# A change to a kernel

A Trainium2 kernel in raw Bass. Each change is traced through the code before it is run; then its result is given, and at the end why.

## The inputs

From the reference program:

~~~python
D_MODEL = 1024
BATCH = 1
SEQ = 512
DEPTH = 1
GRID_W = 64
CTX_LEN = 256
N_HEADS_NA = 8
HEAD_DIM_NA = 64
WIN_H = 8
WIN_W = 16
NA_QCOLS = 16
NA_KCOLS = 32
N_HEADS_MLA = 8
MLA_Q_RANK = 768
MLA_KV_RANK = 256
MLA_NOPE_DIM = 64
MLA_ROPE_DIM = 32
MLA_V_DIM = 64
D_FF = 2816
ROPE_BASE = 10000.0
RMS_EPS = 1e-6
ATTN_QBLOCK = 128
N_MOD = 9
HALF_STEP = 0.5
NA_WIDTH = N_HEADS_NA * HEAD_DIM_NA
MLA_QK_DIM = MLA_NOPE_DIM + MLA_ROPE_DIM
IN_SPLITS = (NA_WIDTH, 2 * NA_WIDTH, 3 * NA_WIDTH, 3 * NA_WIDTH + MLA_Q_RANK,
             3 * NA_WIDTH + MLA_Q_RANK + MLA_KV_RANK,
             3 * NA_WIDTH + MLA_Q_RANK + MLA_KV_RANK + MLA_ROPE_DIM)
IN_COLS = IN_SPLITS[-1] + 2 * D_MODEL
PLE_DIM = 256
ML_HEADS = 4
ML_DQK = 128
ML_DV = 256
ML_CONV = 4
ML_CHUNK = 64
SW_Q_HEADS = 16
SW_KV_HEADS = 4
SW_HEAD_DIM = 64
SW_WINDOW = 128
D_FF_2 = 4 * D_MODEL
EPS = 1e-6
ML_QK_W = ML_HEADS * ML_DQK
ML_V_W = ML_HEADS * ML_DV
SW_Q_W = SW_Q_HEADS * SW_HEAD_DIM
def setup_inputs(seed=0):
    out = dict(first_inputs(seed))
    for name, value in second_inputs(seed + 1).items():
        if name != "x":
            out[name + "_2"] = value
    return out
def setup_inputs(seed=0):
    import zlib
    import numpy as np
    out = dict(_drawn_inputs(seed))
    spreads = {}
    factors = {'norm_g': 4.601,
     'b_gate': 3.954,
     'g_q_lora': 8.0,
     'g_kv_lora': 8.0,
     'rpb': 8.0,
     'mlstm_norm_g_2': 4.099,
     'sinks_2': 36.306,
     'norm_ple_g_2': 35.088}
    for name, (base, spread) in spreads.items():
        noise = np.random.default_rng([zlib.crc32(name.encode()), seed]).standard_normal(out[name].shape)
        drawn = base * np.exp(spread * noise) if base else spread * noise
        out[name] = jnp.asarray(drawn.astype(out[name].dtype))
    for name, factor in factors.items():
        out[name] = (out[name] * factor).astype(out[name].dtype)
    return out
~~~

## The kernel

This version passes the check below. Parts that the changes do not touch are left out, as marked.

~~~python
from contextlib import ExitStack
import numpy as np
import concourse.bass as bass
from concourse import mybir
F32 = mybir.dt.float32
ALU = mybir.AluOpType
ACT = mybir.ActivationFunctionType
AX = mybir.AxisListType
P = 128
D = 1024
KC = D // P
S = 512
CTX = 256
T = S + CTX
# ... lines 15 to 18 left out
N_BLK, Q_COLS, K_COLS, WIN_W = 4, 16, 32, 16
K_START = [min(max(j * Q_COLS - WIN_W // 2, 0), GRID_W - K_COLS) for j in range(N_BLK)]
NA_HEADS, NA_D = 8, 64
ML_Q_RANK, ML_KV_RANK, NOPE, ROPE, V_D = 768, 256, 64, 32, 64
QK_D = NOPE + ROPE
# ... lines 24 to 32 left out
UNITS = [
    ("up1", FF, UNIT), ("down1", 16, 11 * P),
    ("proj", 10, UNIT), ("kr", 1, KC * QK_D), ("uq", 4, 2 * QR * QK_D), ("ukv_k", 1, NA_HEADS * KVR * NOPE),
# ... lines 36 to 45 left out
STREAM = [
# ... lines 47 to 52 left out
    ("ukv_k", "ukv_k", 0, 1, NA_HEADS * KVR * NOPE), ("ukv_v", "ukv_v", 0, 1, KVR * 512),
# ... lines 54 to 166 left out
CONST, N_CONST = _places([("ident", P), ("ones", P), ("rot", QK_D), ("cos", S), ("sin", S), ("select", 4 * P),
                          ("na_mask", N_BLK * K_COLS), ("sw_mask", 2 * P), ("causal", P)])
# ... lines 169 to 179 left out
def build(nc, xT, cB, w_ada, params, consts, weights, rpb, pT, out):
    with ExitStack() as ctx:
# ... lines 182 to 185 left out
        def view(t, at, a, b):
            return t[:, at:at + a * b].rearrange("p (a b) -> p a b", a=a)
        bank = ctx.enter_context(nc.psum_tensor("banks", [P, 8, 512], F32))
# ... lines 189 to 193 left out
        tmp_t = sb("scratch_b", 2 * T)
# ... lines 195 to 197 left out
        bias_t = sb("rpb_rows", NA_HEADS * GRID_H * BIAS_W)
        BIAS = bias_t[:, :].rearrange("p (h a w) -> p h a w", h=NA_HEADS, a=GRID_H)
# ... lines 200 to 202 left out
        stat = sb("stat", 64)
# ... lines 204 to 209 left out
        TMP = view(tmp_t, 0, 2, T)
        SCALE_ROWS = ((0, 3), (3, 6), (6, 8))
        SQ5 = view(sq_t, 0, 3, S)
        TMP5 = view(tmp_t, 0, 3, S)
        MODS = mods_t[:, :].rearrange("p (m c) -> p m c", c=2)
        COEF = coef_t[:, :].rearrange("p (g k c) -> p g k c", g=6, c=2)
        PE2 = view(p_sb, 0, 2, S)
        CS = view(bias_t, 0, 2, D)
        def context_square(k):
            return sq_t[:, k * CTX:(k + 1) * CTX] if k < 6 else tmp_t[:, S + (k - 6) * CTX:S + (k - 5) * CTX]
        ADA_HEAD = view(big, 0, 2 * KC, D)
        ADA_ROW = [bias_t[:, 2 * D:3 * D], p_sb[:, :]]
        def par(name, i=0, n=1, rows=P):
            return prm[0:rows, PARAM[name] + i:PARAM[name] + i + n]
        def con(name, i, n, rows=P):
            return cst[0:rows, CONST[name] + i:CONST[name] + i + n]
        ident, ones = con("ident", 0, P), con("ones", 0, P)
        eps = par("eps")
        HID = view(big, 0, PHASE1, T)
        HR1 = [HID, view(big, PHASE1 * T, PHASE1, T)]
        QA = view(big, 0, 4, S)
        KA = view(big, 2048, 4, T)
        V_TOKENS = [view(big, 19712, 2, S), PE2]
        CQ = view(big, 10240, QR, S)
        CKV = view(big, 13312, KVR, T)
        KR = big[:, 14848:14848 + T]
        VN = view(big, 5120, 10, 512)
        KM = view(big, 2048, NA_HEADS, T)
        OM = view(big, 8192, 4, S)
        QM = view(big, 15616, NA_HEADS, S)
        VM = view(big, 10240, 6, 512)
        NA_ROWS = view(big, 15616, 6, 512)
        NA_TURNED = view(big, 18688, 4, 512)
        NA_BIAS = view(p_sb, 0, 2, 512)
# ... lines 244 to 249 stand in the diff
        def head_of(u):
            return 2 * (u // 8) + u % 2, u // 2 % 4
        PM = view(big, 13312, 3, T)
        MR1 = view(big, 2048, KC, S)
        OUT_SQ, NB_SQ = view(big, 8192, KC, HALF), view(big, 10240, KC, HALF)
        HR = [view(big, 0, PHASE, S), view(big, 4096, PHASE, S)]
        HT = [view(big, 8192, 3, 4 * HALF), view(big, 11264, 2, 4 * HALF)]
        TH = view(big, 13312, 3, 4 * HALF)
        MERGE1_TMPS = [bias_t[:, 1536 + 256 * i:1792 + 256 * i] for i in range(6)]
        MERGE2_TMPS = [big[:, 19472 + 256 * i:19728 + 256 * i] for i in range(4)] + [bm_t[:, 0:256], bm_t[:, 256:512]]
        GATES = [sq_t[:, 0:1024], tmp_t[:, 0:1024]]
        IN_PLACE = (0, 1, 4, 5, 6, 7, 10, 11)
        SUMS_AT = {4: (big, 12288, 4), 5: (bias_t, 0, 4), 6: (big, 6144, 2), 7: (big, 10240, 2)}
        def row_sum(buffer, rows, i, p, n=1):
            if buffer in (10, 11) and i == 0:
                return rows[:, 2 * p:2 * (p + n):2, THIRDS:T]
            if buffer in IN_PLACE and i == 0:
                return rows[:, 2 * p:2 * (p + n):2, HALF:S]
            if buffer in (9, 10, 11):
                if buffer == 9:
                    t, at = (cst, 2 * P) if i == 0 else (big, 12672 + (i - 1) * 4 * THIRDS)
                else:
                    t, at = (big, 9216 + 3 * (i - 1) * THIRDS) if buffer == 10 else (big, 12672 + 2 * (i - 1) * THIRDS)
                return t[:, at + p * THIRDS:at + (p + n) * THIRDS].rearrange("p (k t) -> p k t", k=n)
            if buffer == 3:
                return (H if i < 2 else X)[:, i % 2 * 4 + p:i % 2 * 4 + p + n, S:T]
            if buffer == 8:
                if i > 1:
                    return X[:, i % 2 * 4 + p:i % 2 * 4 + p + n, S:T]
                t, at = (tmp_t, i * 4 * HALF + p * HALF) if i == 0 or p < 2 else (bm_t, (p - 2) * HALF)
# ... lines 280 to 286 left out
            elif buffer == 1 and i == 3:
                t, at = (sq_t, 2 * S) if p < 2 else (tmp_t, 2 * S)
# ... lines 289 to 295 left out
        SQA, SQB = sq_t[:, 0:2 * S], tmp_t[:, 0:2 * S]
# ... lines 297 to 327 left out
        def tmps(v):
            s = v % 2
            if v < V_FFN1:
                t = (sq_t, tmp_t)[s]
# ... lines 332 to 350 left out
        MINUS_M = [rs[:, 0:S], bm_t[:, :]]
        NUM_SQ = view(big, 19472, 2, S)
        landed = [sem(f"weights_landed_{i}") for i in range(RING)]
        unit_begun = sem("unit_begun")
        inputs_landed, rpb_landed, stored = sem("inputs_landed"), sem("rpb_landed"), sem("output_stored")
        consts_landed, gates_landed = sem("consts_landed"), sem("late_gates_landed")
        half_landed = [sem("tokens_landed_0"), sem("tokens_landed_1")]
        N_LOADS = 2
        dve_c, act_c = sem("dve_chain"), sem("act_chain")
        def stages(count, name, *signals):
            shared = {s: sem(f"{name}_{s}") for s in signals}
            return [dict(shared, base=i * KC, turn=i) for i in range(count)]
        def st(name, *signals):
            return stages(1, name, *signals)[0]
        ada = st("ada", "c_landed", "c_ctx_landed", "silu", "landed0", "landed1", "landed2", "landed3", "landed4", "pair_landed0", "pair_landed1", "done", "got")
        p_landed = sem("p_landed")
        up1 = st("up1", "done", "act", "free")
        out1 = st("sublayer", "done", "free", "sq", "sq_used")
        out1s = [dict(out1, base=i * KC) for i in range(2)]
        out2 = st("add", "done")
        n0 = st("norm_0", "sq", "sq_used", "root", "scaled", "ready")
        na, nb = (st(f"norm_{n}", "y_root", "xnew", "sq", "sq_used", "root", "scaled", "ready") for n in ("a", "b"))
        nas = [dict(na, base=i * KC, turn=i) for i in range(2)]
        na_context = dict(na, base=2 * KC, turn=2)
        nbs = [dict(nb, base=i * KC, turn=i) for i in range(2)]
        late = st("norm_late", "xnew", "sq", "sq_used", "root", "ready", "y_root")
        nmix = [dict(late, base=i * KC, turn=i, scaled_before=i * KC) for i in range(2)]
        nmlp = [dict(late, base=(2 + i) * KC, turn=2 + i, scaled_before=(2 + i) * KC) for i in range(2)]
        nple = dict(late, turn=4, scaled_before=4 * KC)
# ... lines 380 to 386 stand in the diff
        gen = st("mla_gen", "kr", "kr_roped", "q", "qc", "rot4", "rot", "q_roped", "k", "kc", "v", "vc")
        mrg1, mrg2 = stages(2, "merge", "gate", "free")
        ple = st("ple", "done", "gate", "free")
        conv = st("conv", "raw", "mixed", "ready")
        prj2 = st("proj2", "done", "act", "dve")
        gate = st("gates", "pre", "exp", "lf", "soft", "rows", "cols", "ready")
        ml = st("mlstm", "bcast", "minus_m", "diag", "e", "s", "w", "used", "acc", "num", "sq", "ssq", "total", "root", "head")
        og = st("ogate", "done", "act", "gate", "free")
        sums, sums_c, prod = sem("weight_sums"), sem("weight_sums_chain"), sem("fast_products")
        snap, c11, took = sem("first_copied"), sem("c11_taken"), sem("products_taken")
        silued, hid, hts = sem("second_gate"), sem("hidden_done"), sem("row_sums")
        first_done, first_act = sem("first_unit_done"), sem("first_unit_act")
        sq1, sq2, sq3 = (dict(sq, turn=2 * i, done_before=9 * i, added_before=5 * i)
                         for i, sq in enumerate(stages(3, "squares", "done", "added", "used")))
        SQUARES_AFTER = {1: (0,), 2: (1, 2), 3: (3, 4), 4: (5, 6), 5: (7,)}
        SQUARES_LATER = {3: (0, 1), 4: (2, 3, 4), 5: (5, 6, 7)}
        PLE_BANK = (1, 3, 4, 5)
        MIX_SUM = 7
        MIX_SQ, MIX_Y_SQ = view(big, 4096, KC, HALF), view(big, 6144, KC, HALF)
        EMB = view(cst, 2 * P, 4, S)
        EMB_BANK = (3 * (V_FFN3 % 2) + 1, 3 * (V_FFN3 % 2) + 2, 5 - 3 * (V_FFN3 % 2), 7)
        FIRST2 = (V_UP2[2] + 1) % 2
        HALVED_BANK, HALVED1_BANK = ((3 * (vs[0] % 2) + 2, 3 * (vs[1] % 2) + 2, 3 * (vs[0] % 2), 3 * (vs[0] % 2) + 1)
                                     for vs in (HALVED, HALVED1))
        def first2_bank(f, w):
            return 3 * FIRST2 + w if f == 0 else 6 + w
        def first2_rows(f):
            at = 5 * FIRST2 * HALF + f * S
            return bias_t[:, at:at + S]
# ... lines 416 to 425 left out
        def q_blocks(b):
            dst = QA[:, b, :].rearrange("p (j r c) -> p r j c", j=N_BLK, r=GRID_H)
            return dst, bank[:, Q_BANK[b], :].rearrange("p (r j c) -> p r j c", r=GRID_H, j=N_BLK)
# ... lines 429 to 432 left out
        N_WINDOW_LOADS = 2 * N_BLK * 4
# ... lines 434 to 437 left out
        def context_rows(b):
            if 4 <= b < 6:
                return VN[:, 2 * N_BLK:, (b - 4) * 256:(b - 3) * 256]
# ... lines 441 to 471 left out
        def _(sp):
# ... lines 473 to 501 left out
            for name, part, first_unit, count, floats in STREAM:
                n, whole = SEQ[name], 0
                if isinstance(first_unit, tuple):
                    for o in range(count):
                        load_pair(n + o, part, o + sum(first_unit[3:]), *first_unit[0:3])
                    continue
                unit = BASE[part] + first_unit
                if name == "kr":
                    sp.wait_ge(took, 5 * V_PROJ[2])
                    sp.wait_ge(c11, copied_upto(V_PROJ[2] - 1))
                    for j in range(N_BLK):
                        for r in range(4):
                            for c in range(2):
                                sp.dma_start(*window_values(j, r, c)).then_inc(vn_landed, 16)
# ... lines 516 to 544 left out
        def _(pe):
# ... lines 546 to 748 left out
            def transposed(at, rows):
                return nc.tensor.transpose(at, rows, ident)
            def attention(g, units, scores, pieces, turn, values, s_freed, t_banks, o_banks, per_out, together,
# ... lines 752 to 756 left out
                for i in range(units + 3):
# ... lines 758 to 763 left out
                    if 2 <= i < units + 2:
                        u = i - 2
                        pe.wait_ge(g["norm"], u + 1)
# ... lines 767 to 773 left out
                    if i >= 3 and (i - 3) % together == together - 1:
# ... lines 775 to 777 left out
                        if u % per_out == together - 1 and out >= o_banks:
                            pe.wait_ge(g["oc"], out - o_banks + 1)
                        values(u).then_inc(g["pv"], 1)
# ... lines 781 to 821 left out
            turn_over(6, tmp_t)
            pe.wait_ge(inputs_landed, 16 * N_LOADS)
            norm_sums(n0, BOTH[0:1], (6,))
            turn_over(5, tmp_t)
# ... lines 826 to 912 left out
            last.then_inc(proj["done"], 1)
            pe.wait_ge(c11, copied_upto(V_LATER - 1))
            pe.wait_ge(took, 5 * V_LATER)
            pe.wait_ge(proj["act"], 2 + contexts_upto(9))
            def lora_sums():
                pe.wait_ge(proj["act"], 2 + contexts_upto(9) + 1)
                pe.wait_ge(lora["sq_used"], QR + 2)
                nc.tensor.matmul(bank[:, 4, :], ones, SQ[:, 0, 0:S], start=True, stop=True)
                nc.tensor.matmul(bank[:, 5, 0:CTX], ones, SQ[:, 0, S:T], start=True,
                                 stop=True).then_inc(lora["sq_used"], 1)
            def na_scores(u):
                h, j = head_of(u)
                e = NA_D * (h % 2)
                b = NA_S[u % 4]
                q = QA[e:e + NA_D, h // 2, j * P:(j + 1) * P]
                return [lambda: nc.tensor.matmul(bank[:, b, 0:256].rearrange("p (r w) -> p r w", w=K_COLS), q,
                                                 grid_cols(KA[e:e + NA_D, h // 2, 0:S], K_START[j]), start=True, stop=True),
                        lambda: nc.tensor.matmul(bank[:, b, 256:512], q, KA[e:e + NA_D, h // 2, S:T], start=True,
                                                 stop=True)]
            for w in range(16 + 3):
                if w < 16:
                    if w >= 2:
                        pe.wait_ge(ana["max"], 2 * w - 2)
                    even, odd = na_scores(2 * w), na_scores(2 * w + 1)
                    even[0]()
                    odd[0]()
                    even[1]().then_inc(ana["s"], 1)
                    odd[1]().then_inc(ana["s"], 1)
                    if w == 2:
# ... lines 942 to 958 stand in the diff
                    if j == 0 and h >= 4:
                        pe.wait_ge(ana["oc"], h // 2 - 1)
                    for c in range(4):
                        for e in range(2):
                            v = VN[:, 2 * j + c if c < 2 else 6 + c, NA_D * (h + e):NA_D * (h + e + 1)]
                            last = nc.tensor.matmul(bank[NA_D * e:NA_D * (e + 1), 4 + h // 2 % 2, j * P:(j + 1) * P], v,
                                                    NA_TURNED[:, (u + e) % 4, c * P:(c + 1) * P], start=(c == 0),
                                                    stop=(c == 3))
                    last.then_inc(ana["pv"], 1)
            pe.wait_ge(ana["oc"], NA_HEADS // 2)
            pe.wait_ge(gen["rot4"], 1)
            for x, y, c in BOTH:
                last = nc.tensor.matmul(bank[NOPE:QK_D, 6 + c, 0:y - x], ADD4, KR[:, x:y], start=True, stop=True,
                                        tile_position=(0, NOPE))
            last.then_inc(gen["kr"], 1)
            def uq_columns(h, k, a, b):
                at = (h % 2 * QR + k) * QK_D
                return slot(SEQ["uq"] + h // 2, at + a, b - a)
            def uq_nope(t):
                begin(SEQ["uq"] + t)
                if t >= 2:
                    pe.wait_ge(gen["qc"], t)
                for k in range(QR):
                    if t == 0:
                        pe.wait_ge(lora["normed"], k + 1)
                    for e in range(2):
                        last = mm(bank[64 * e:64 * e + NOPE, 4 + t % 2, :], uq_columns(2 * t + e, k, 0, NOPE), CQ[:, k, :],
                                  k == 0, k == QR - 1)
                        if k == 0 and e == 0 and t % 2 == 0:
# ... lines 988 to 1020 left out
            for t in range(NA_HEADS // 2):
# ... lines 1022 to 1042 left out
            pe.wait_ge(gen["kc"], NA_HEADS // 2)
# ... lines 1044 to 1059 left out
            attention(amla, NA_HEADS * 4, mla_scores,
                      lambda u: [[PM[:, u % 3, c * P:(c + 1) * P] for c in r] for r in (range(3), range(3, 6))],
                      transposed, mla_values, amla["exp"], (4, 5), 2, 8, 2)
            pe.wait_ge(amla["oc"], NA_HEADS // 2)
# ... lines 1064 to 1217 left out
            def gate_columns():
                pe.wait_ge(asw["oc"], 8)
                pe.wait_ge(gate["rows"], 1)
                for c in range(4):
                    last = nc.tensor.transpose(bank[:, 7, c * 4:(c + 1) * 4], ROWS[0:4, 2, c * P:(c + 1) * P],
                                               con("ident", 0, 4, 4))
# ... lines 1224 to 1348 left out
        def _(act):
# ... lines 1350 to 1360 left out
            def inverse_roots(parts, sums, signal, features):
                for (a, b, _), (n, at) in zip(parts, sums):
                    last = A(rs[:, a:b], bank[:, n, at:at + b - a], ACT.Ln, bias=eps, scale=1.0 / features)
# ... lines 1364 to 1366 left out
                for a, b, _ in parts:
                    A(rs[:, a:b], rs[:, a:b], ACT.Exp, scale=-0.5).then_inc(signal, 1)
# ... lines 1369 to 1372 left out
            def norm(g, parts, shift, banks=(6, 5)):
                act.wait_ge(g["sq_used"], g["base"] + KC)
                root(g, parts, banks, g["root"], D)
                if shift is not None:
                    for k in range(KC):
                        for c, (a, b, col) in enumerate(parts):
                            act.wait_ge(g["scaled"], g["base"] + len(parts) * k + c + 1)
                            A(H[:, k, a:b], H[:, k, a:b], ACT.Identity,
                              bias=MODS[:, shift * KC + k, col:col + 1]).then_inc(g["ready"], 1)
# ... lines 1382 to 1392 left out
            def out1_rows(i, o):
# ... lines 1394 to 1398 left out
                A(H[:, o, x:y], at, ACT.Copy).then_inc(out1["free"], 1)
# ... lines 1400 to 1406 left out
            def nb_shifts(i, ks):
                x, y, col = HALVES[i]
                for k in ks:
                    act.wait_ge(nb["scaled"], KC * i + k + 1)
                    A(H[:, k, x:y], H[:, k, x:y], ACT.Identity,
                      bias=MODS[:, 6 * KC + k, col:col + 1]).then_inc(nb["ready"], 1)
            def fast_snap(v):
# ... lines 1414 to 1417 left out
                A(s1, zones(v)[0], ACT.Copy).then_inc(snap, 1)
# ... lines 1419 to 1436 left out
            def up3_units(js, i):
                if i >= 2:
                    act.wait_ge(prod, 7 * (V_DOWN3[i - 2][3] + 1))
                for j in js:
# ... lines 1441 to 1443 left out
                    A(HR[i % 2][:, 2 * (j % 4), 0:HALF], zones(v)[0], ACT.Copy).then_inc(c11, 1)
# ... lines 1445 to 1456 left out
            def fast_gate(g, v, q, biases, between=None):
# ... lines 1458 to 1461 left out
                A(GATES[q][:, 0:HALF], zones(v)[0], ACT.Sigmoid, bias=biases[0]).then_inc(c11, 1)
# ... lines 1463 to 1465 left out
                else:
                    A(GATES[q][:, HALF:S], GATES[q][:, HALF:S], ACT.Sigmoid, bias=biases[0])
                    A(GATES[q][:, S:], GATES[q][:, S:], ACT.Sigmoid, bias=biases[1]).then_inc(g["gate"], 1)
            def attention(g, units, exp_rows, pieces, turned_to, t_banks, freed, turned_first, between=None):
# ... lines 1470 to 1475 left out
                for i in range(units + 2):
# ... lines 1477 to 1480 left out
                    if i >= 2:
                        u = i - 2
                        if freed(u) > 0:
                            act.wait_ge(g["pv"], freed(u))
                        for q, width in enumerate(pieces(u)):
                            n = upto[u] + q
                            act.wait_ge(g["t"], n + 1)
                            A(turned_to(u, q, width), bank[:, t_banks[n % len(t_banks)], 0:width],
                              ACT.Copy).then_inc(g["tc"], 1)
# ... lines 1490 to 1503 left out
            def opening_shifts(c, ks):
                a, b, col = BOTH[c]
                for k in ks:
                    act.wait_ge(n0["scaled"], c * KC + k + 1)
                    act.wait_ge(ada["got"], (KC + 1) * c + k + 2)
                    A(H[:, k, a:b], H[:, k, a:b], ACT.Identity, bias=MODS[:, k, col:col + 1]).then_inc(n0["ready"], 1)
# ... lines 1510 to 1554 left out
            for m, v in enumerate(V_DOWN1[0]):
                fast_snap(v)
                act.wait_ge(prod, 7 * v + 5)
                A(Y1F[:, 2 * m, :], zones(v)[0], ACT.Copy).then_inc(c11, 1)
# ... lines 1559 to 1565 left out
            for m, v in enumerate(HALVED1):
                act.wait_ge(prod, halved_product("first", m, HALVED1))
                act.wait_ge(took, halved_taken("c21", m - 2, HALVED1) if m >= 2 else 5 * (v - 1))
                A(tmps(v)[0], zones(v)[0], ACT.Copy).then_inc(snap, 1)
# ... lines 1570 to 1582 left out
            norm(nas[0], HALVES[0:1], 3, (NA_SUM,))
# ... lines 1584 to 1589 left out
            norm(nas[1], HALVES[1:2], 3, (5,))
            norm_squares(na_context, CONTEXT)
            norm(na_context, CONTEXT, 3, (5,))
            for b in (0, 2):
                act.wait_ge(proj["done"], b + 1)
                A(*q_blocks(b), ACT.Copy, scale=NA_D ** -0.5).then_inc(proj["act"], 1)
            for b in PROJ_FAST:
                v = V_PROJ[b]
                if with_context(b):
                    act.wait_ge(proj["done"], 4 + contexts_upto(b))
                    A(context_rows(b), bank[:, 6 + v % 2, :].rearrange("p (k t) -> p k t", k=2),
                      ACT.Copy).then_inc(proj["act"], 1)
                fast_snap(v)
                act.wait_ge(prod, 7 * v + 5)
                A(proj_part(b, 0, 0), like(proj_part(b, 0, 0), zones(v)[0]), ACT.Copy).then_inc(c11, 1)
                if b in (4, 5):
                    for k in range(3 * (b - 4), 3 * (b - 4) + 3):
                        if k == 0:
                            act.wait_ge(took, 5 * (V_PROJ[8] + 1))
                        if k >= 2:
                            act.wait_ge(lora["sq_used"], k - 1)
                        A(LORA_SQ[:, k % 2, :], CQ[:, k, :], ACT.Square).then_inc(lora["sq"], 1)
                if b == 2:
                    act.wait_ge(lora["sq_used"], QR + 1)
                    root(lora, LAT, (LORA_BANK,), lora["root"], ML_Q_RANK)
            act.wait_ge(proj["done"], 4 + contexts_upto(9) + 1)
            A(KR[:, 0:S], bank[:, KR_AT, :], ACT.Copy)
            A(KR[:, S:T], bank[:, KR_AT + 1, 0:CTX], ACT.Copy).then_inc(proj["act"], 1)
            act.wait_ge(took, 5 * V_LATER)
            act.wait_ge(c11, copied_upto(V_LATER - 1))
            for k in range(KVR):
# ... lines 1621 to 1627 stand in the diff
                    root(lora, BOTH, (4, 5), lora["root"], ML_KV_RANK)
                if i < NA_HEADS * N_BLK:
# ... lines 1630 to 1640 stand in the diff
            A(KR[NOPE:QK_D, S:T], bank[NOPE:QK_D, 7, 0:CTX], ACT.Copy).then_inc(proj["act"], 1)
            for i in range(6):
                act.wait_ge(gen["q"], i + 1)
                if i % 3 == 2:
                    A(Q_ROPE[:, i // 3, :], bank[:, 6, :], ACT.Copy, scale=QK_D ** -0.5).then_inc(gen["qc"], 1)
                    continue
                t = 2 * (i // 3) + i % 3
                for e in range(2):
                    last = A(QM[0:NOPE, 2 * t + e, :], bank[64 * e:64 * e + NOPE, 4 + t % 2, :], ACT.Copy,
                             scale=QK_D ** -0.5)
                last.then_inc(gen["qc"], 1)
            for t in range(NA_HEADS // 2):
                act.wait_ge(gen["k"], t + 1)
                for e in range(2):
                    A(KM[0:NOPE, 2 * t + e, 0:S], bank[64 * e:64 * e + NOPE, 2 * (t % 2), :], ACT.Copy)
                    last = A(KM[0:NOPE, 2 * t + e, S:T], bank[64 * e:64 * e + NOPE, 2 * (t % 2) + 1, 0:CTX], ACT.Copy)
                last.then_inc(gen["kc"], 1)
            def mla_exp(u, upto):
                if u >= 3:
                    act.wait_ge(amla["t"], upto[u - 2])
                s = u % 2
                A(PM[:, u % 3, :], bank[:, 2 * s:2 * s + 2, :].rearrange("p a b -> p (a b)")[:, 0:T], ACT.Exp,
                  bias=stat_col(u, 0), accum_out=stat_col(u, 2)).then_inc(amla["exp"], 1)
            attention(amla, NA_HEADS * 4, mla_exp, lambda u: [384, 384],
                      lambda u, q, w: mla_turned(u)[:, q * w:(q + 1) * w], (4, 5), lambda u: u // 2 - 1, True)
            act.wait_ge(amla["pv"], NA_HEADS * 2)
            for o in range(4):
                for q in (0, 1):
                    fast_gate(mrg1, V_MERGE1["gate", q, o], q, tuple(par("b_gate", q * KC + 2 * o + m) for m in range(2)))
# ... lines 1670 to 1698 left out
            for m, v in enumerate(V_DOWN2[0]):
                fast_snap(v)
                act.wait_ge(prod, 7 * v + 5)
                A(Y1[:, 2 * m, :], zones(v)[0], ACT.Copy).then_inc(c11, 1)
# ... lines 1703 to 1719 left out
            for m, v in enumerate(HALVED):
                act.wait_ge(prod, halved_product("first", m))
                act.wait_ge(took, halved_taken("c21", m - 2) if m >= 2 else 5 * (v - 1))
                A(tmps(v)[0], zones(v)[0], ACT.Copy).then_inc(snap, 1)
# ... lines 1724 to 1738 left out
            norm(nmix[0], HALVES[0:1], None, (MIX_SUM,))
# ... lines 1740 to 1744 left out
            norm(nmix[1], HALVES[1:2], None, (MIX_SUM,))
# ... lines 1746 to 1750 left out
            for q in range(4):
                last = A(KS[64 * (q // 2):64 * (q // 2) + 64, q % 2, :],
                         bank[64 * (q % 2):64 * (q % 2) + 64, PROJ2_BANK[0], :], ACT.Copy, scale=SW_D ** -0.5)
            last.then_inc(prj2["act"], 1)
            act.wait_ge(prj2["done"], 3)
            A(VS[:, 0:2, :], bank[:, PROJ2_BANK[2], :].rearrange("p (t n) -> p t n", t=2),
              ACT.Copy).then_inc(prj2["act"], 1)
            for m, v in enumerate(V_VM):
                fast_snap(v)
                act.wait_ge(prod, 7 * v + 5)
                A(value_rows(m, 0, 0), like(value_rows(m, 0, 0), zones(v)[0]), ACT.Copy).then_inc(c11, 1)
            for m, v in enumerate(V_QSW):
                fast_snap(v)
                act.wait_ge(prod, 7 * v + 5)
                A(QS[:, 2 * m, 0:HALF], zones(v)[0], ACT.Copy).then_inc(c11, 1)
            def sw_exp(u, upto):
                s, lo = u % 3, (P if u % 4 == 0 else 0)
                for e in range(2):
                    p = SQ5[:, s, e * 256 + lo:(e + 1) * 256]
                    A(p, p, ACT.Exp, bias=stat_col(u, e), scale=-1.0,
                      accum_out=stat_col(u, 2 + e))
                A(stat_col(u, 6, 2), stat_col(u, 4, 2), ACT.Exp).then_inc(asw["biased"], 1)
            def og_rows(b):
                act.wait_ge(og["done"], b + 1)
                A(OG[b], bank[:, OG_BANK[b], :], ACT.Copy).then_inc(og["act"], 1)
# ... lines 1776 to 1781 left out
            A(ROWS[0:4, 5, :], ROWS[0:4, 5, :], ACT.Exp, scale=-1.0).then_inc(gate["exp"], 1)
            act.wait_ge(gate["exp"], 1)
            A(ROWS[0:4, 5, :], ROWS[0:4, 5, :], ACT.Ln, bias=con("ones", 0, 1, 4)).then_inc(gate["soft"], 1)
            def minus_maxima(h):
                act.wait_ge(ml["bcast"], 2 * h + 1)
                A(MINUS_M[h % 2], bank[:, 0, :], ACT.Copy, scale=-1.0).then_inc(ml["minus_m"], 1)
            def decays(h, c):
                act.wait_ge(ml["diag"], 4 * h + c + 1)
                if c < 3:
                    A(SQ5[:, c % 2, P:S - c * P], MINUS_M[h % 2][:, (c + 1) * P:S], ACT.Exp, bias=ACOL[:, c, h:h + 1])
                A(SQ5[:, c % 2, 0:P], SQ5[:, c % 2, 0:P], ACT.Exp, bias=ACOL[:, c, h:h + 1]).then_inc(ml["e"], 1)
# ... lines 1793 to 1800 left out
            for h in range(X_HEADS):
# ... lines 1802 to 1804 left out
                A(SQ5[:, 2, :], bank[:, 1, :], ACT.Exp, scale=-1.0)
# ... lines 1806 to 1819 left out
                A(SQ5[:, 2, :], SQ5[:, 2, :], ACT.Ln, scale=1.0 / X_DV).then_inc(act_c, 1)
                roots[0] += 1
                act.wait_ge(act_c, roots[0])
                A(SQ5[:, 2, :], SQ5[:, 2, :], ACT.Exp, scale=-0.5).then_inc(ml["root"], 1)
# ... lines 1824 to 1844 left out
            def embedded(o):
                act.wait_ge(ple["done"], o + 1)
                A(EMB[:, o, :], bank[:, EMB_BANK[o], :], ACT.Copy).then_inc(ple["gate"], 1)
# ... lines 1848 to 1898 left out
        def _(dve):
# ... lines 1900 to 1909 left out
            def norm(g, parts, scale, shifted):
                dve.wait_ge(g["root"], g["turn"] + len(parts))
                for k in range(KC):
                    for a, b, col in parts:
                        V.scalar_tensor_tensor(H[:, k, a:b], X[:, k, a:b], scale(k, col), rs[:, a:b], ALU.mult,
# ... lines 1915 to 2158 left out
            def scaled(g, i, ks, scale, signal):
                x, y, col = HALVES[i]
                dve.wait_ge(g["root"], g["turn"] + 1)
                for k in ks:
                    V.scalar_tensor_tensor(H[:, k, x:y], X[:, k, x:y], scale(k, col), rs[:, x:y], ALU.mult,
# ... lines 2164 to 2188 left out
            def stat_col(u, i, n=1):
                return stat[:, 16 * (u % 4) + i:16 * (u % 4) + i + n]
            def attention(g, units, maxima, normalise, per_out, together, take):
                for i in range(units + 4):
                    u = i - 4
                    if u >= 0 and u % per_out == per_out - 1:
                        dve.wait_ge(g["pv"], (u + 1) // together)
                        take(u // per_out).then_inc(g["oc"], 1)
# ... lines 2197 to 2237 left out
            mark(V.memset(tmp_t[:, 0:S], 1.0))
# ... lines 2239 to 2323 left out
            norm(nas[0], HALVES[0:1], modulated(SCALE2), True)
# ... lines 2325 to 2331 left out
            norm(nas[1], HALVES[1:2], modulated(SCALE2), True)
# ... lines 2333 to 2339 left out
            norm(na_context, CONTEXT, modulated(SCALE2), True)
# ... lines 2341 to 2349 left out
                fast_c21(v, proj_part(b, 1, 0))
                fast_c12(v, proj_part(b, 0, 1))
                if b in (4, 5):
                    for k in range(3 * (b - 4), 3 * (b - 4) + 3):
                        dve.wait_ge(lora["sq"], k + 1)
                        if k == 0:
                            V.tensor_copy(LORA_SUM, LORA_SQ[:, 0, :]).then_inc(lora["sq_used"], 1)
                        else:
                            dve.wait_ge(lora["sq_used"], k)
                            V.tensor_tensor(LORA_SUM, LORA_SUM, LORA_SQ[:, k % 2, :], ALU.add).then_inc(lora["sq_used"], 1)
                if b == 3:
                    dve.wait_ge(lora["root"], 1)
                    for k in range(QR):
                        V.scalar_tensor_tensor(CQ[:, k, :], CQ[:, k, :], par("g_q", k), rs[:, 0:S], ALU.mult,
                                               ALU.mult).then_inc(lora["normed"], 1)
            def na_maxima(u):
                dve.wait_ge(ana["s"], u + 1)
                dve.wait_ge(ana["bias"], u + 1)
                if u >= 6:
                    dve.wait_ge(ana["t"], u - 5)
                V.tensor_tensor_reduce(NA_ROWS[:, u % 6, :], bank[:, NA_S[u % 4], :], NA_BIAS[:, u % 2, :], -1.0, -BIG_NEG,
                                       ALU.add, ALU.min, stat_col(u, 0)).then_inc(ana["max"], 1)
            def na_take(w):
                dst = QA[:, w, :].rearrange("p (r j c) -> p j r c", r=GRID_H, j=N_BLK)
                src = bank[:, 4 + w % 2, :].rearrange("p (j r c) -> p j r c", j=N_BLK, r=GRID_H)
                return V.tensor_copy(dst, src)
            def na_turned(u):
                if u >= 4:
                    dve.wait_ge(ana["pv"], u // 2 - 1)
# ... lines 2379 to 2388 stand in the diff
                    dve.wait_ge(ana["pv"], 4 * w + 4)
                    na_take(w).then_inc(ana["oc"], 1)
                if i < NA_HEADS * N_BLK:
                    na_maxima(i)
# ... lines 2393 to 2402 stand in the diff
                    if i == 11:
                        last.then_inc(gen["rot4"], 1)
            dve.wait_ge(lora["root"], 3)
            for k in range(KVR):
                V.scalar_tensor_tensor(CKV[:, k, :], CKV[:, k, :], par("g_kv", k), rs[:, :], ALU.mult,
                                       ALU.mult).then_inc(lora["normed"], 1)
            dve.wait_ge(lora["normed"], QR + KVR)
            dve.wait_ge(gen["kr"], 2)
            part = slice(NOPE, QK_D)
            mark(V.tensor_tensor(TMP[part, 1, 0:S], bank[part, 3, :], cst[part, CONST["sin"]:CONST["sin"] + S], ALU.mult))
            link(V.tensor_tensor(KR[part, 0:S], KR[part, 0:S], cst[part, CONST["cos"]:CONST["cos"] + S], ALU.mult))
            link(V.tensor_tensor(KR[part, 0:S], KR[part, 0:S], TMP[part, 1, 0:S], ALU.add))
            for h in range(NA_HEADS):
                last = V.tensor_copy(KM[NOPE:QK_D, h, :], KR[NOPE:QK_D, :])
                if h < NA_HEADS - 1:
                    mark(last)
            last.then_inc(gen["kr_roped"], 1)
            link(V.memset(ROT4, 0.0))
            for g in range(4):
                at = slice(ROPE * g, ROPE * (g + 1))
                last = V.tensor_copy(ROT4[at, at], cst[NOPE:QK_D, CONST["rot"] + NOPE:CONST["rot"] + QK_D])
            last.then_inc(gen["rot4"], 1)
            for g in range(4):
                at = slice(ROPE * g, ROPE * (g + 1))
                V.tensor_copy(COS4[at, :], cst[NOPE:QK_D, CONST["cos"]:CONST["cos"] + S])
                last = V.tensor_copy(SIN4[at, :], cst[NOPE:QK_D, CONST["sin"]:CONST["sin"] + S])
            link(last)
            for r in range(2):
                dve.wait_ge(gen["rot"], r + 1)
# ... lines 2432 to 2443 left out
            def mla_maxima(u):
                s = u % 2
                V.tensor_reduce(stat_col(u, 0), bank[:, 2 * s:2 * s + 2, :].rearrange("p a b -> p (a b)")[:, 0:T],
                                AX.X, ALU.max, negate=True).then_inc(amla["max"], 1)
            def mla_normalise(u):
                dve.wait_ge(amla["exp"], u + 1)
                link(V.reciprocal(stat_col(u, 3), stat_col(u, 2)))
                V.tensor_scalar(PM[:, u % 3, :], PM[:, u % 3, :], stat_col(u, 3), None, ALU.mult).then_inc(amla["norm"], 1)
            attention(amla, NA_HEADS * 4, mla_maxima, mla_normalise, 8, 2,
# ... lines 2453 to 2490 left out
            norm(nmix[0], HALVES[0:1], plain("mix_g"), False)
# ... lines 2492 to 2495 left out
            norm(nmix[1], HALVES[1:2], plain("mix_g"), False)
# ... lines 2497 to 2529 left out
            def sw_maxima(u):
# ... lines 2531 to 2533 left out
                for e in range(2):
                    ins = V.tensor_tensor_reduce(SQ5[:, u % 3, e * 256 + lo:(e + 1) * 256], bank[:, 2 * s + e, lo:256],
                                                 con("sw_mask", lo, 256 - lo), -1.0,
                                                 nsink[:, 2 * pair + e:2 * pair + e + 1], ALU.add, ALU.min,
                                                 stat_col(u, e))
# ... lines 2539 to 2541 left out
                V.tensor_tensor(stat_col(u, 4, 2), par("sinks", 2 * pair, 2), stat_col(u, 0, 2),
# ... lines 2543 to 2554 left out
            def sw_normalise(u):
                lo = P if u % 4 == 0 else 0
                dve.wait_ge(asw["biased"], u + 1)
                link(V.tensor_tensor(stat_col(u, 10, 2), stat_col(u, 2, 2), stat_col(u, 6, 2), ALU.add))
                link(V.reciprocal(stat_col(u, 10, 2), stat_col(u, 10, 2)))
                for e in range(2):
                    p = SQ5[:, u % 3, e * 256 + lo:(e + 1) * 256]
                    ins = V.tensor_scalar(p, p, stat_col(u, 10 + e), None, ALU.mult)
                    if e == 0:
                        mark(ins)
                ins.then_inc(asw["norm"], 1)
# ... lines 2566 to 2583 left out
            def ml_diagonal(h, c):
# ... lines 2585 to 2588 left out
                V.tensor_tensor(SQ5[:, c % 2, 0:P], MINUS_M[h % 2][:, c * P:(c + 1) * P], con("causal", 0, P),
                                ALU.add).then_inc(ml["diag"], 1)
# ... lines 2591 to 2660 left out
            norm(nple, LAT, plain("ple_g"), False)
# ... lines 2662 to 2675 left out
        def _(pool):
# ... lines 2677 to 2680 left out
            def weight_sums(v):
# ... lines 2682 to 2690 left out
                T = nc.gpsimd.tensor_tensor
# ... lines 2692 to 2700 left out
                pool.wait_ge(sums_c, 2 * v + 1)
                T(w[1], a22, w[2], ALU.subtract).then_inc(sums_c, 1)
                pool.wait_ge(sums_c, 2 * v + 2)
                T(w[3], a12, w[1], ALU.subtract).then_inc(sums, 1)
            pool.wait_ge(ada["landed4"], 16)
            ada_row(0)
            pool.wait_ge(n0["sq"], 2 * KC)
            F = nc.gpsimd.tensor_tensor
            F(sq_t[:, 0:S], sq_t[:, 0:S], tmp_t[:, S:2 * S], ALU.add).then_inc(n0["sq"], 1)
            F(sq_t[:, S:2 * S], sq_t[:, S:2 * S], sq_t[:, 2 * S:3 * S], ALU.add).then_inc(n0["sq"], 1)
            pool.wait_ge(n0["sq"], 2 * KC + 2)
            F(sq_t[:, 0:S], sq_t[:, 0:S], sq_t[:, S:2 * S], ALU.add).then_inc(n0["sq"], 1)
            pool.wait_ge(n0["scaled"], 2 * KC)
            for v in range(V_FFN1):
                weight_sums(v)
                if v == 0:
                    ada_row(1)
                for r in ROWS_OF[v]:
                    ada_row(r)
            pool.wait_ge(ada["done"], 2 * N_MOD * KC)
            pool.dma_start(bias_t[:, :], rpb).then_inc(rpb_landed, 16)
            pool.wait_ge(sq1["added"], sq1["added_before"] + 5)
            pool.wait_ge(prod, 7 * V_FFN1)
            weight_sums(V_FFN1)
            pool.wait_ge(na["xnew"], 2 * KC)
            for v in range(V_FFN1 + 1, V_LATER):
                weight_sums(v)
            pool.wait_ge(inputs_landed, 16 * N_LOADS)
            pool.wait_ge(rpb_landed, 16)
# ... lines 2730 to 2736 stand in the diff
                at = K_START[j] - Q_COLS * j + Q_COLS
                nc.gpsimd.tensor_tensor(NA_BIAS[:, u % 2, 0:256].rearrange("p (a k) -> p a k", a=8),
                                        BIAS[:, h, :, at:at + K_COLS], con("na_mask", j * K_COLS, K_COLS).unsqueeze(1)
                                        .to_broadcast([P, GRID_H, K_COLS]), ALU.add).then_inc(ana["bias"], 1)
            pool.wait_ge(ana["oc"], NA_HEADS // 2)
            weight_sums(V_LATER)
            pool.wait_ge(amla["oc"], NA_HEADS // 2)
            for v in range(V_LATER + 1, V_BEFORE2):
                if v == V_FFN2:
                    pool.wait_ge(nb["xnew"], 2 * KC)
                weight_sums(v)
            pool.wait_ge(ml["used"], 4 * X_HEADS)
            for v in range(V_BEFORE2, V_FFN3):
                weight_sums(v)
            pool.wait_ge(mrg2["free"], 8)
            pool.dma_start(PE2, pT).then_inc(p_landed, 16)
            for v in range(V_FFN3, V_END):
                weight_sums(v)
def _tiles(w, cols=P):
    k, n = w.shape
    return w.reshape(k // P, P, n // cols, cols).transpose(2, 1, 0, 3)
def _cols(v):
    return v.reshape(-1, P).T
def _weights(i):
    out = np.zeros((N_UNITS, P, UNIT), np.float32)
    def put(name, units):
        units = units.reshape(units.shape[0], P, -1)
        out[BASE[name]:BASE[name] + len(units), :, 0:units.shape[2]] = units
    def paired(w):
# ... lines 2766 to 2776 left out
    ukv = i["w_ukv"][0].reshape(ML_KV_RANK, NA_HEADS, 2, 64)
# ... lines 2778 to 2780 left out
    def with_branches(g, a, b):
        both = [np.concatenate([g[q * KC:(q + 1) * KC], _tiles(w)], 2) for q, w in ((0, a), (1, b))]
        return np.stack(both, 1).reshape(2 * KC, P, -1)
# ... lines 2784 to 2822 left out
def _consts():
# ... lines 2824 to 2826 left out
    put("ident", np.eye(P))
# ... lines 2828 to 2848 left out
    for j in range(N_BLK):
# ... lines 2850 to 2857 left out
def _rpb_rows(rpb):
    pad = np.pad(rpb, ((0, 0), (0, 0), (Q_COLS, Q_COLS + 1)))
    out = np.zeros((GRID_H, Q_COLS, NA_HEADS, GRID_H, BIAS_W), np.float32)
# ... lines 2861 to 2886 left out
~~~

## The check

Each version is built for the chip and then run in the instruction-level simulator with its race detector on. The run must end, and the outputs must be finite and agree with the reference within bounds. A version can fail by a data race, a semaphore race, a deadlock, NaN or inf, wrong values, a read of memory that it has not written, or a refusal by the build. The simulator fills memory that was never written with NaN and refuses most reads of bytes that still belong to an earlier tile. The race detector takes semaphore waits and drains, with what follows from them, as order. Queue order serves between TensorE's matmuls and transposes, except in the row-tile case below; on another engine it does not order a compute instruction's write after an earlier compute instruction's read, whatever the distance. It also counts as data races, when nothing orders them, two engines on one PSUM bank and 32-partition quadrant, reads included; two matmuls from different row tiles of one tiling mode into one bank and quadrant; and two Pool instructions in which different Q7 cores both read or both write the same 16 partitions, the cores being counted from each operand's start partition. A wait on an engine's compute instruction covers its earlier compute instructions. Most reads of SBUF or PSUM bytes last written under another tensor's name are refused, padding included.

## Change 1, to the kernel above

~~~diff
--- before.py
+++ after.py
@@ -244,6 +244,7 @@
         LORA_SQ, LORA_SUM, LORA_BANK = view(big, 13312, 2, S), big[:, 14336:14336 + S], 6 + V_PROJ[2] % 2
         COS4, SIN4 = big[:, 8192:8704], big[:, 8704:9216]
         Q_ROPE = view(big, 9216, 2, S)
+        NA_INVERSE = view(tmp_t, 0, 4, P)
         ROT4, ADD4 = bm_t[:, 0:P], bm_t[:, P:P + ROPE]
         def mla_turned(u):
             return (tmp_t if u % 4 < 2 else bias_t)[:, u % 2 * T:(u % 2 + 1) * T]
@@ -380,7 +381,7 @@
         nfin = [dict(late, base=(4 + i) * KC, turn=5 + i, scaled_before=(5 + i) * KC) for i in range(2)]
         proj = st("proj", "done", "act", "dve")
         vn_landed = sem("window_values_landed")
-        ana = st("att_na", "s", "bias", "max", "exp", "inverse", "norm", "t", "tc", "pv", "oc")
+        ana = st("att_na", "s", "bias", "max", "exp", "inverse", "diag", "t", "turned_even", "turned_odd", "pv", "oc")
         amla = st("att_mla", "s", "max", "exp", "norm", "t", "tc", "pv", "oc")
         asw = st("att_sw", "s", "biased", "max", "norm", "t", "tc", "pv", "oc")
         lora = st("lora", "sq", "sq_used", "root", "normed")
@@ -942,17 +943,19 @@
                         lora_sums()
                 if 2 <= w < 16 + 2:
                     for u in (2 * w - 4, 2 * w - 3):
-                        pe.wait_ge(ana["norm"], u + 1)
+                        pe.wait_ge(ana["diag"], u + 1)
                         if u >= 2:
-                            pe.wait_ge(ana["tc"], u - 1)
+                            pe.wait_ge(ana["turned_odd" if u % 2 else "turned_even"], u // 2)
                         for c in range(4):
-                            last = nc.tensor.transpose(bank[:, 2 + u % 2, c * P:(c + 1) * P],
-                                                       NA_ROWS[:, u % 6, c * P:(c + 1) * P], ident)
+                            last = nc.tensor.matmul(bank[:, 2 + u % 2, c * P:(c + 1) * P],
+                                                    NA_ROWS[:, u % 6, c * P:(c + 1) * P], NA_INVERSE[:, u % 4, :],
+                                                    start=True, stop=True)
                         last.then_inc(ana["t"], 1)
                 if w >= 3:
                     u = 2 * w - 6
                     h, j = head_of(u)
-                    pe.wait_ge(ana["tc"], u + 2)
+                    pe.wait_ge(ana["turned_even"], u // 2 + 1)
+                    pe.wait_ge(ana["turned_odd"], u // 2 + 1)
                     if w == 3:
                         pe.wait_ge(lora["root"], 3)
                         pe.wait_ge(vn_landed, 16 * N_WINDOW_LOADS)
@@ -1621,7 +1624,8 @@
                 A(SQ[:, k, :], CKV[:, k, :], ACT.Square).then_inc(lora["sq"], 1)
             def stat_col(u, i, n=1):
                 return stat[:, 16 * (u % 4) + i:16 * (u % 4) + i + n]
-            for i in range(NA_HEADS * N_BLK + 1):
+            act.wait_ge(vn_landed, 16 * N_WINDOW_LOADS)
+            for i in range(NA_HEADS * N_BLK + 3):
                 if i == 5:
                     act.wait_ge(lora["sq_used"], QR + 3)
                     act.wait_ge(lora["normed"], QR)
@@ -1630,11 +1634,12 @@
                     act.wait_ge(ana["max"], i + 1)
                     A(NA_ROWS[:, i % 6, :], NA_ROWS[:, i % 6, :], ACT.Exp, bias=stat_col(i, 0), scale=-1.0,
                       accum_out=stat_col(i, 2)).then_inc(ana["exp"], 1)
-                if i >= 1:
-                    u = i - 1
-                    act.wait_ge(ana["inverse"], u + 1)
-                    A(NA_ROWS[:, u % 6, :], NA_ROWS[:, u % 6, :], ACT.Copy,
-                      scale=stat_col(u, 3)).then_inc(ana["norm"], 1)
+                if i % 2 == 1 and i >= 5:
+                    u = i - 4
+                    if u >= 4:
+                        act.wait_ge(ana["pv"], u // 2 - 1)
+                    act.wait_ge(ana["t"], u + 1)
+                    A(NA_TURNED[:, u % 4, :], bank[:, 3, :], ACT.Copy).then_inc(ana["turned_odd"], 1)
             act.wait_ge(ana["oc"], NA_HEADS // 2)
             act.wait_ge(gen["kr"], 1)
             A(KR[NOPE:QK_D, 0:S], bank[NOPE:QK_D, 6, :], ACT.Copy)
@@ -2379,10 +2384,13 @@
                 if u == 0:
                     dve.wait_ge(vn_landed, 16 * N_WINDOW_LOADS)
                 dve.wait_ge(ana["t"], u + 1)
-                V.tensor_copy(NA_TURNED[:, u % 4, :], bank[:, 2 + u % 2, :]).then_inc(ana["tc"], 1)
-            def na_inverse(u):
-                dve.wait_ge(ana["exp"], u + 1)
-                V.reciprocal(stat_col(u, 3), stat_col(u, 2)).then_inc(ana["inverse"], 1)
+                V.tensor_copy(NA_TURNED[:, u % 4, :], bank[:, 2, :]).then_inc(ana["turned_even"], 1)
+            def na_inverse(w):
+                dve.wait_ge(ana["exp"], 2 * w + 2)
+                if w >= 2:
+                    dve.wait_ge(ana["diag"], 2 * w - 2)
+                both = stat[:, 32 * (w % 2):32 * (w % 2) + 32].rearrange("p (u i) -> p u i", u=2)
+                V.reciprocal(both[:, :, 3:4], both[:, :, 2:3]).then_inc(ana["inverse"], 1)
             for i in range(NA_HEADS * N_BLK + 8):
                 if i >= 14 and (i - 14) % 8 == 0:
                     w = (i - 14) // 8
@@ -2393,10 +2401,10 @@
                 if i == 1:
                     dve.wait_ge(lora["sq"], QR + KVR)
                     V.tensor_tensor(SQ[:, 0, :], SQ[:, 0, :], SQ[:, 1, :], ALU.add).then_inc(lora["sq_used"], 1)
-                if 4 <= i < NA_HEADS * N_BLK + 4:
-                    na_turned(i - 4)
-                if 1 <= i <= NA_HEADS * N_BLK:
-                    na_inverse(i - 1)
+                if i % 2 == 0 and 2 <= i <= NA_HEADS * N_BLK:
+                    na_inverse(i // 2 - 1)
+                if i % 2 == 1 and 5 <= i < NA_HEADS * N_BLK + 5:
+                    na_turned(i - 5)
                 if 8 <= i < 12:
                     at = slice(ROPE * (i - 8), ROPE * (i - 7))
                     last = V.tensor_copy(ADD4[at, :], ident[at, at])
@@ -2730,7 +2738,18 @@
             pool.wait_ge(consts_landed, 16)
             pool.wait_ge(vn_landed, 16 * N_WINDOW_LOADS)
             nc.gpsimd.memset(NA_BIAS[:, :, 256:512], 0.0)
-            for u in range(NA_HEADS * N_BLK):
+            def inverse_diagonal(u):
+                pool.wait_ge(ana["inverse"], u // 2 + 1)
+                if u >= 4:
+                    pool.wait_ge(ana["t"], u - 3)
+                nc.gpsimd.tensor_tensor(NA_INVERSE[:, u % 4, :], ident, stat[:, 16 * (u % 4) + 3:16 * (u % 4) + 4]
+                                        .to_broadcast([P, P]), ALU.mult).then_inc(ana["diag"], 1)
+            for u in range(NA_HEADS * N_BLK + 2):
+                if u >= 2 and u % 2 == 0:
+                    inverse_diagonal(u - 2)
+                    inverse_diagonal(u - 1)
+                if u >= NA_HEADS * N_BLK:
+                    continue
                 h, j = head_of(u)
                 if u >= 2:
                     pool.wait_ge(ana["max"], u - 1)
~~~

### Trace

1. Hunks in order.
 - Names: `NA_INVERSE` is `tmp_t` columns 0 to 511, as four [128,128] blocks.
 - Semaphores: `ana` loses "norm" and "tc", and gains "diag", "turned_even" and "turned_odd".
 - PE: the four transposes per unit become four matmuls of `NA_ROWS` against a diagonal block, into bank `2 + u % 2`. The waits become "diag" and the two "turned" semaphores.
 - ACT: the normalising Copy goes. A copy of odd units out of bank 3 comes in, the loop bound goes from 33 to 35 trips, and a `vn_landed` wait is added.
 - DVE: `na_turned` now serves even units from bank 2. `na_inverse(w)` takes the reciprocal of two units at once through a strided view of `stat`. The order of the calls in the loop changes.
 - Pool: `inverse_diagonal(u)` is added and interleaved with the bias adds, and the loop bound goes from 32 to 34.

2. `NA_INVERSE`: does another user of `tmp_t` overlap in time? The earlier product scratch and the turned MLA tiles live in `tmp_t`. Pool's first write there waits on `ana["inverse"]`, which follows exp, then max, then s. PE issues the first scores only after `pe.wait_ge(took, 5 * V_LATER)` and `pe.wait_ge(c11, copied_upto(V_LATER - 1))`. Products up to `V_LATER - 1` are therefore taken. The later `TMP[part, 1, ...]` starts at column 768, outside 0 to 511. The exact layout of `tmps(v)` past `V_FFN1` is left out, but the `took` wait covers those products.

3. Mathematics of the matmul. `lhsT.T @ rhs` with lhsT = rows [query, key] and rhs = diag(1/sum) gives [key, query] scaled per query. That is the normalised transpose. The output of each is 128 fp32 columns of one bank with `start=True`. The four groups use disjoint columns and each is finished by its one matmul, so clearing the written bits harms nothing. Values are sound.

4. Reciprocal view. `stat[:, 32*(w%2): +32]` split into u=2, i=16 holds units 2w and 2w+1, because `stat_col(u, i)` is at `16 * (u % 4) + i`. For w=1 the columns are 32 to 63, units 2 and 3. Columns 3 and 2 of each half match the scalars, so shape and place agree. The count on "inverse" is now one per pair, and `inverse_diagonal(u)` waits for `u // 2 + 1`: units 0 and 1 need 1, units 2 and 3 need 2. Consistent.

5. Operands of the new Pool instruction: `ident`, the broadcast `stat` column and `NA_INVERSE` are all SBUF, so the rule that GpSimd cannot touch PSUM is kept. Every operand starts at partition 0.

6. Order on each queue over the first trips. Pool, from the diff:
 `if u >= 2 and u % 2 == 0: inverse_diagonal(u - 2); inverse_diagonal(u - 1)`, and only afterwards the bias add with `.then_inc(ana["bias"], 1)`.
 - u=0: bias add, "bias" = 1.
 - u=1: bias add, "bias" = 2.
 - u=2: `inverse_diagonal(0)` first, with `pool.wait_ge(ana["inverse"], 1)`. The bias add of unit 2 stands behind it on the same queue.

7. DVE over the same trips. The body is take, then `if i < NA_HEADS * N_BLK: na_maxima(i)`, then the i == 1 sum, then `na_inverse(i // 2 - 1)` for even i from 2.
 - i=0: `na_maxima(0)` waits "s" 1 and "bias" 1. Met.
 - i=1: `na_maxima(1)` waits "bias" 2, met. The lora sum follows, waiting on `lora["sq"]`, which ACT issues before its loop.
 - i=2: `na_maxima(2)` comes first: `dve.wait_ge(ana["bias"], u + 1)`, that is 3. `na_inverse(0)`, the first increment of "inverse", stands behind it.

8. Is there any other source for the third "bias" count, or for the first "inverse" count? "bias" is incremented only by Pool's tensor_tensor in that loop, and "inverse" only by `V.reciprocal` in `na_inverse`. Both loops are fully printed by the hunks and their context, and no other increment of either is printed. So Pool at u=2 holds for "inverse" >= 1, which DVE gives only after passing "bias" >= 3. Pool gives that third count only after passing its own wait. Neither can move.

9. Might the wait be passed by a later instruction of the same queue? The Trainium skill's page on PSUM says that ScalarE, VectorE and GpSimdE queues are strict FIFO; only TensorE pulls weight loads ahead. The waits block in program order, so the cycle is not escaped. The removed code had Pool wait only on `ana["max"]` at u - 1 (1 at u=2), given by `na_maxima(0)`, which had passed already. That is why it ran before.

10. What do the other engines reach by then? PE at w=0 and w=1 issues scores 0 to 3. At w=2 it waits "max" >= 2, which is met, and issues units 4 and 5. Then it waits "diag" >= 1, which never comes. ACT does exp of units 0 and 1, then waits "max" >= 3 at i=2. All four stop here, whatever the timing.

11. Remaining places, briefly.
 - ACT at i=5 copies unit 1: `u = i - 4`, "t" >= 2. "turned_odd" counts one per odd unit, and PE asks `u // 2` before reusing bank 3: unit 3 asks 1. Right.
 - The last ACT trip is i=34, and the last odd is 33, giving u=29. For unit 31, i=35 would be needed, and `range(NA_HEADS * N_BLK + 3)` ends at 34. Is unit 31 lost?

12. Correction to that count: range(35) does end at 34, so odd i runs 5 to 33 and u runs 1 to 29, which is 15 copies. PE at w=18 has u=30 and waits "turned_odd" >= 16, which would not arrive. This is a second hang, at the end of the loop, independent of the first. DVE's even copies run i=5 to 35, u=0 to 30, which is 16. That side is complete.

13. Could a race come before the stop? Before it only units 0 and 1 have run maxima and exp. Scores use the same banks and waits as before, and neither the new buffer nor bank 2 or 3 copies have been touched by the new instructions. Nothing new is accessed.

14. Forecast: the first fault is the Pool and DVE cycle at unit 2, "inverse" >= 1 against "bias" >= 3, certain on every schedule. The missing sixteenth odd copy would be a second hang. The kernel should stop without finishing.

Verdict before the run: it deadlocks (chance of passing: 2 in 100).

### Result

The version deadlocked.

~~~text
DeadlockException: Deadlock detected!
simulate(): machine quiescent with 57 timeline(s) still parked — deadlock:
  core 0 I-12644: parked on SemWait { wait: SyncWait { sync_type: semaphore, id: 165, ant_name: Some("att_na_bias"), wait_mode: sem_ge_imm, wait_value: Some(3), wait_reg: None }, receive_overhead_ns: 7 }
  core 0 I-16813: parked on SemWait { wait: SyncWait { sync_type: semaphore, id: 168, ant_name: Some("att_na_inverse"), wait_mode: sem_ge_imm, wait_value: Some(1), wait_reg: None }, receive_overhead_ns: 35 }
[cut]
~~~

## Trying a fix

Steps 6 to 8 found this cycle: DVE's `att_na_bias` wait for 3 and Pool's `att_na_inverse` wait for 1. The other parked timelines are cut. Pool must add bias 2 before diagonals 0 and 1. Step 12's missing sixteenth odd copy needs one more ACT trip.

~~~diff
--- before.py
+++ after.py
@@ -1626,5 +1626,5 @@
                 return stat[:, 16 * (u % 4) + i:16 * (u % 4) + i + n]
             act.wait_ge(vn_landed, 16 * N_WINDOW_LOADS)
-            for i in range(NA_HEADS * N_BLK + 3):
+            for i in range(NA_HEADS * N_BLK + 4):
                 if i == 5:
                     act.wait_ge(lora["sq_used"], QR + 3)
@@ -2746,7 +2746,7 @@
                                         .to_broadcast([P, P]), ALU.mult).then_inc(ana["diag"], 1)
             for u in range(NA_HEADS * N_BLK + 2):
-                if u >= 2 and u % 2 == 0:
+                if u >= 3 and u % 2 == 1:
+                    inverse_diagonal(u - 3)
                     inverse_diagonal(u - 2)
-                    inverse_diagonal(u - 1)
                 if u >= NA_HEADS * N_BLK:
                     continue
~~~

Pool now gives "bias" 3 at u=2 and asks for "inverse" 1 only at u=3. The last Pool trip, u=33, builds diagonals 30 and 31. ACT's trip i=35 copies unit 31, so "turned_odd" reaches 16. Recounting the steady state finds no further cycle, and slot reuse is held by "t", "diag" and "pv". The risk left is a race the deadlock hid, for instance another use of `tmp_t` or banks 2 and 3 in left-out lines. Chance of passing: 87 in 100.

The patched version passed the check.

The run confirms that both loops now end and the outputs agree; it did not test either hunk alone, so the ACT trip rests on the count, and the patched version was not run on a chip. The patch cures the cycle and gives up only one Pool trip of lead for each pair of diagonals. The text above the patch says "Pool must add bias 2 before diagonals 0 and 1". Pool need not: DVE could instead call `na_inverse` ahead of `na_maxima`, which by the printed waits also breaks this cycle (not run).

## Why change 1 failed

Two engines that issue in order stop for good when each waits for a count that the other issues behind its own wait. This follows from the code's waits, with the Trainium skill's page on PSUM stating that VectorE and GpSimdE queues are strict FIFO. Before the change, Pool's loop waited on nothing that DVE gave after the maxima of the same trip. A chip would hang too: the skill's debugging page names unsatisfiable semaphore waits as a cause (not run).

The trace in hindsight. The forecast before the run was right, and steps 6 to 8 decided it. Step 2 leans on the left-out layout of `tmps(v)`. The second hang, from steps 11 and 12, also recounts: odd i from 5 to 33 is 15 copies against 16 asked. The failing run stopped before reaching it; the patched version lacks it, since its loop of 36 trips includes i=35, but no run showed that hang by itself.

To carry over. When a change puts a new wait into an in-order engine's loop ahead of an existing increment, run the first trips of both engines side by side and check that the count awaited is not issued behind a wait on that same increment, directly or through a third engine; also recount the last trip of any loop whose lag changes.
